# A change to a kernel

A Trainium2 kernel in raw Bass. Each change is traced through the code before it is run; then its result is given, and at the end why.

## The inputs

From the reference program:

~~~python
D_MODEL = 1024
BATCH = 1
SEQ = 256
DEPTH = 1
N_META = 16
EPS = 1e-6
MLA_HEADS = 8
Q_LORA = 384
KV_LORA = 256
QK_NOPE = 64
QK_ROPE = 32
V_DIM = 64
ROPE_BASE = 10000.0
Q_BLOCK = 128
LRU_WIDTH = D_MODEL
LRU_BLOCKS = 8
LRU_BW = LRU_WIDTH // LRU_BLOCKS
CONV_WIDTH = 4
LRU_C = 8.0
N_EXPERTS = 32
TOP_K = 4
D_FF = D_MODEL
SWIGLU_ALPHA = 1.702
SWIGLU_LIMIT = 7.0
EXPERT_BLOCK = 128
OFF_CQ = 0
OFF_CKV = OFF_CQ + Q_LORA
OFF_KR = OFF_CKV + KV_LORA
OFF_RX = OFF_KR + QK_ROPE
OFF_RG = OFF_RX + LRU_WIDTH
OFF_GATE = OFF_RG + LRU_WIDTH
D_IN = OFF_GATE + 2 * D_MODEL
kernel_name = 'hybrid_mla_rglru_moe_meta'
_drawn_inputs = setup_inputs
def setup_inputs(seed: int = 0) -> dict:
    key = jax.random.key(seed)
    ks = jax.random.split(key, 32)
    f32 = jnp.float32
    def nrm(k, shape, scale):
        return jax.random.normal(k, shape, f32) * scale
    def gain(k, shape):
        return 1.0 + 0.01 * jax.random.normal(k, shape, f32)
    L = DEPTH
    a0 = jax.random.uniform(ks[13], (L, LRU_WIDTH), f32, 0.9, 0.999)
    return {
        'x': nrm(ks[0], (BATCH, SEQ, D_MODEL), 1.0),
        'meta_tokens': nrm(ks[1], (N_META, D_MODEL), 1.0),
        'norm_mix_g': gain(ks[2], (L, D_MODEL)),
        'w_in': nrm(ks[3], (L, D_MODEL, D_IN), D_MODEL ** -0.5),
        'b_gate': nrm(ks[4], (L, 2 * D_MODEL), 0.02),
        'q_norm_g': gain(ks[5], (L, Q_LORA)),
        'w_uq': nrm(ks[6], (L, Q_LORA, MLA_HEADS * (QK_NOPE + QK_ROPE)), Q_LORA ** -0.5),
        'kv_norm_g': gain(ks[7], (L, KV_LORA)),
        'w_ukv': nrm(ks[8], (L, KV_LORA, MLA_HEADS * (QK_NOPE + V_DIM)), KV_LORA ** -0.5),
        'w_ao': nrm(ks[9], (L, MLA_HEADS * V_DIM, D_MODEL), (MLA_HEADS * V_DIM) ** -0.5),
        'conv_w': nrm(ks[10], (L, CONV_WIDTH, LRU_WIDTH), CONV_WIDTH ** -0.5),
        'conv_b': nrm(ks[11], (L, LRU_WIDTH), 0.02),
        'w_rg_a': nrm(ks[12], (L, LRU_BLOCKS, LRU_BW, LRU_BW), LRU_BW ** -0.5),
        'b_rg_a': nrm(ks[14], (L, LRU_WIDTH), 0.02),
        'w_rg_x': nrm(ks[15], (L, LRU_BLOCKS, LRU_BW, LRU_BW), LRU_BW ** -0.5),
        'b_rg_x': nrm(ks[16], (L, LRU_WIDTH), 0.02),
        'rg_lambda': jnp.log(a0) - jnp.log1p(-a0),
        'w_ro': nrm(ks[17], (L, LRU_WIDTH, D_MODEL), LRU_WIDTH ** -0.5),
        'w_out': nrm(ks[18], (L, D_MODEL, D_MODEL), D_MODEL ** -0.5),
        'norm_ffn_g': gain(ks[19], (L, D_MODEL)),
        'w_router': nrm(ks[20], (L, D_MODEL, N_EXPERTS), D_MODEL ** -0.5),
        'b_router': nrm(ks[21], (L, N_EXPERTS), 0.01),
        'w_up': nrm(ks[22], (L, N_EXPERTS, D_MODEL, 2 * D_FF), D_MODEL ** -0.5),
        'b_up': nrm(ks[23], (L, N_EXPERTS, 2 * D_FF), 0.02),
        'w_down': nrm(ks[24], (L, N_EXPERTS, D_FF, D_MODEL), D_FF ** -0.5),
        'b_down': nrm(ks[25], (L, N_EXPERTS, D_MODEL), 0.02),
        'norm_final_g': gain(ks[26], (D_MODEL,)),
    }
def setup_inputs(seed=0):
    import zlib
    import numpy as np
    out = dict(_drawn_inputs(seed))
    spreads = {}
    factors = {'b_gate': 3.245,
     'q_norm_g': 4.503,
     'kv_norm_g': 3.686,
     'b_rg_a': 33.802,
     'b_rg_x': 13.977,
     'b_up': 5.218,
     'b_down': 20.99,
     'norm_final_g': 176.431,
     'conv_b': 3.084,
     'norm_ffn_g': 3.097,
     'b_router': 4.33}
    for name, (base, spread) in spreads.items():
        noise = np.random.default_rng([zlib.crc32(name.encode()), seed]).standard_normal(out[name].shape)
        drawn = base * np.exp(spread * noise) if base else spread * noise
        out[name] = __import__('jax').numpy.asarray(drawn.astype(out[name].dtype))
    for name, factor in factors.items():
        out[name] = (out[name] * factor).astype(out[name].dtype)
    return out
~~~

## The kernel

This version passes the check below. Parts that the changes do not touch are left out, as marked.

~~~python
import math
from contextlib import ExitStack
import numpy as np
import concourse.bass as bass
from concourse import mybir
F32 = mybir.dt.float32
I32 = mybir.dt.int32
ALU = mybir.AluOpType
ACT = mybir.ActivationFunctionType
AX_X = mybir.AxisListType.X
P = 128
D = 1024
# ... lines 13 to 23 left out
E = 32
# ... lines 25 to 33 left out
KT = D // P
QT = Q_LORA // P
KVT = KV_LORA // P
# ... lines 37 to 43 left out
SLOTS = 16
SLOT = 2048
CAP = 64
BLOCKS = SEQ // CAP
# ... lines 48 to 51 left out
HALVED = (0, 1, 2, 4, 5, 6, 7, 10, 11)
SECOND_HALVED = (6, 7, 8, 9, 10, 11)
UNITS_E = PER_EXPERT // SPAN
# ... lines 55 to 75 left out
def constants():
# ... lines 77 to 95 left out
    b[:, slice(*CB["slot_id"])] = np.arange(P) % CAP + 1
    n = np.arange(NCOL)
    b[:, slice(*CB["pick"])] = (n[None, :] % E == np.arange(P)[:, None] % E)
    b[:, slice(*CB["block_base"])] = CAP * (n // E)
    return a, b
def mixer_loads():
# ... lines 102 to 107 left out
    for g, kind in enumerate(("gr", "ro")):
# ... lines 109 to 115 left out
LOAD_AT = {(kind, a): n for n, (kind, a, w) in enumerate(LOADS)}
def landings(n):
    return sum(1 for j in range(n % SLOTS, n + 1, SLOTS) if j and LOADS[j][0] != "sum")
MIX_LANDINGS = [landings(M0 - SLOTS + (s - M0) % SLOTS) for s in range(SLOTS)]
def load_width(kind, w):
    return {"in": KT * w, "gr": 4 * w, "ro": 4 * w, "sum": 0, "uq": QT * w, "ukv": KVT * w, "ao": 4 * w, "out": 4 * w, "gates": 4 * P}[kind]
def pack_mixer(g):
    packed = np.zeros((M0, P, SLOT), np.float32)
    for n, (kind, a, w) in enumerate(LOADS):
        if kind == "sum":
            continue
# ... lines 127 to 145 left out
def layer(nc, x_in, xT_in, vec_in, ca_in, cb_in, w_mix, b_gate,
          w_router, b_router, w_exp, b_up, b_down, norm_final_g, out):
    with ExitStack() as ctx:
# ... lines 149 to 152 left out
        ring = sb("ring", [P, SLOTS, SLOT])
# ... lines 154 to 159 left out
        ps = ctx.enter_context(nc.psum_tensor("ps", [P, 8, 512], F32))
        at = [0]
        def view(n, start=None):
            a = at[0] if start is None else start
            if start is None:
# ... lines 165 to 191 left out
        S = view(2 * 2 * KEYS, gel_at + KT * SEQ + 128).rearrange("p (k c t) -> p k c t", k=2, c=2)
# ... lines 193 to 208 left out
        UNIT = SPAN * SLOT
        LATE = SPARE + 4 * UNIT
# ... lines 211 to 213 left out
        seventh = view(SLOT, LATE)
# ... lines 215 to 220 left out
        sel = view(2 * CAP, LATE + 4608).rearrange("p (b t) -> p b t", b=2)
        selm = view(TT * E, LATE + 4608 + CAP).rearrange("p (i e) -> p i e", i=TT)
# ... lines 223 to 225 left out
        actT2 = view(512, LATE + 4736).rearrange("p (j t) -> p j t", j=4)
# ... lines 227 to 241 left out
        w12_22 = view(SLOT, SPARE + UNIT + SLOT).rearrange("p (k n) -> p k n", k=4)
        w21_11 = view(SLOT, SPARE + 2 * UNIT).rearrange("p (k n) -> p k n", k=4)
        w11_22 = view(SLOT, SPARE + 3 * UNIT).rearrange("p (k n) -> p k n", k=4)
# ... lines 245 to 287 left out
        bdn = RING[3][:, SLOT + 1536:2 * SLOT]
# ... lines 289 to 331 left out
        slot_loaded = [sem(f"slot_loaded{s}") for s in range(SLOTS)]
        unit_loaded = [sem(f"unit{r}_loaded") for r in range(2 * UNITS_E)]
# ... lines 334 to 386 left out
        turn2_done, turn2_ready, y2_ready, last_scat = (
            sem(n) for n in ("turn2_done", "turn2_ready", "y2_ready", "last_scat"))
        f_sumsq, f_std, f_rs, gained, fin_dve, fin_act, out_stored = (
            sem(n) for n in ("f_sumsq", "f_std", "f_rs", "gained", "fin_dve", "fin_act", "out_stored"))
# ... lines 391 to 401 left out
        JOB = {job: n for n, job in enumerate(jobs)}
# ... lines 403 to 408 left out
        def _(spe):
            spe.dma_start(vec[:, :], vec_in[:, :]).then_inc(vec_in_s, 16)
            for c in range(4):
                q = SLOT // 4
                spe.dma_start(ring[:, 0, q * c:q * c + q], w_mix[0, :, q * c:q * c + q]).then_inc(head_in[c], 16)
            for n, (kind, a, w) in enumerate(LOADS):
                s = n % SLOTS
                if n == 0:
                    spe.wait_ge(head_in[1], 16)
                    continue
                if kind == "sum":
                    continue
                if n >= SLOTS:
                    spe.wait_ge(weights_used, n - SLOTS + 1)
                used = load_width(kind, w)
                spe.dma_start(ring[:, s, 0:used], w_mix[n, :, 0:used]).then_inc(slot_loaded[s], 16)
                if n == 5:
                    for k in range(TT):
                        spe.dma_start(X[:, k, :], x_in[0, P * k:P * k + P, :]).then_inc(x_in_s, 16)
            def fetch(n, c):
                r = UNITS_E * (n % 2) + c
                spe.dma_start(RING[r], w_exp[n, c // 2, :, UNIT * (c % 2):UNIT * (c % 2) + UNIT]).then_inc(unit_loaded[r], 16)
            def fetch_half(n, c, h):
                r = UNITS_E * (n % 2) + c
                a = UNIT * (c % 2) + SLOT * h
                spe.dma_start(RING[r][:, SLOT * h:SLOT * h + SLOT], w_exp[n, c // 2, :, a:a + SLOT]).then_inc(unit_loaded[r], 16)
            for c in range(6):
                spe.wait_ge(weights_used, M0 - SLOTS + SPAN * (c + 1))
                if c == 3:
                    fetch_half(0, 3, 0)
                    spe.dma_start(RING[3][:, SLOT:SLOT + 1536], w_exp[2, 1, :, UNIT + SLOT:UNIT + SLOT + 1536]).then_inc(ahead_in, 16)
                else:
                    fetch(0, c)
                if c == 2:
                    fetch_half(1, 0, 0)
            fetch_half(1, 5, 1)
            spe.wait_ge(recT_done, 4)
            fetch_half(1, 0, 1)
            fetch_half(1, 1, 0)
            spe.wait_ge(product_done, 1)
            fetch_half(1, 1, 1)
            spe.wait_ge(product_done, 2)
            fetch_half(1, 4, 0)
            spe.wait_ge(product_done, 3)
            fetch_half(1, 5, 0)
            for h in range(4):
                spe.wait_ge(weights_used, M0 - 4 + h + 1)
                fetch_half(1, 2 + h // SPAN, h % SPAN)
            fetch_half(1, 4, 1)
            spe.wait_ge(h_sumsq, TT + 1)
            spe.wait_ge(logT_done, TT)
            spe.dma_start(seventh, w_exp[0, 1, :, UNIT + SLOT:UNIT + 2 * SLOT]).then_inc(seventh_in, 16)
            paired_up = [(2, c) for c in range(4)] + [(3, c) for c in range(4)] + [(2, 4), (2, 5), (3, 4), (3, 5)]
            for at, (n, c) in enumerate(paired_up + [(n, c) for n in range(4, 8) for c in range(UNITS_E)]):
                r = UNITS_E * (n % 2) + c
                used = M0 + SPAN * at
                if n == 2 and c == 3:
                    spe.wait_ge(weights_used, used + 1)
                    fetch_half(n, c, 0)
                elif n < 4 and r in HALVED:
                    for h in range(SPAN):
                        spe.wait_ge(weights_used, used + h + 1)
                        fetch_half(n, c, h)
                    if n == 3 and c == 0:
                        spe.wait_ge(gpickT_done, 1)
                        spe.dma_start(bdn, w_exp[2, 1, :, UNIT + SLOT + 1536:UNIT + 2 * SLOT]).then_inc(ahead_in, 16)
                else:
                    spe.wait_ge(weights_used, used + SPAN)
                    fetch(n, c)
            def fetch_pair(it, u, p):
                spe.dma_start(PAIR[3 * (u % 2) + p], w_exp[it * UNROLL + (u + 8), p, :, :])\
                   .then_inc(pair_loaded[3 * (u % 2) + p], 16)
            with spe.Fori(0, PAIRED) as it:
                for u in range(UNROLL):
                    for p in range(3):
                        spe.wait_ge(weights_used, it * (UNROLL * PER_EXPERT) + (M0 + PER_EXPERT * (u + 6) + 4 * (p + 1)))
                        fetch_pair(it, u, p)
            for n, c in [(E - 4, c) for c in range(UNITS_E)] + [(E - 3, c) for c in range(UNITS_E)] \
                    + [(E - 2, c) for c in range(4)] + [(E - 1, c) for c in range(4)]:
                spe.wait_ge(weights_used, M0 + PER_EXPERT * (n - 2) + SPAN * (c + 1))
                fetch(n, c)
            def fetch_part(r, n, t, lo, hi):
                a = SLOT * (t % 2)
                return spe.dma_start(RING[r][:, a + lo:a + hi], w_exp[n, 2, :, SLOT * t + lo:SLOT * t + hi])
            for t in range(4):
                spe.wait_ge(weights_used, M0 + PER_EXPERT * (E - 4) + KT + t + 1)
# ... lines 495 to 505 stand in the diff
                with spe.Fori(0, BLOCKS - 1) as j:
                    with spe.Fori(0, E) as e:
                        spe.wait_ge(weights_used, j * (E * PER_EXPERT) + e * PER_EXPERT + (M0 + E * PER_EXPERT))
                        for c in range(UNITS_E):
                            spe.dma_start(RING[c], w_exp[e, c // 2, :, UNIT * (c % 2):UNIT * (c % 2) + UNIT])\
                               .then_inc(slot_loaded[c], 16)
                spe.wait_ge(more_done, (BLOCKS - 1) * E + 1)
            spe.wait_ge(gather_done, E)
            spe.dma_start(gfin, norm_final_g.rearrange("(a d) -> a d", a=1).broadcast_to([P, D])).then_inc(gfin_in, 16)
            for i, c, ready, count in ((0, 0, fin_dve, 1), (0, 1, fin_dve, 2), (1, 0, fin_dve, 3)):
                spe.wait_ge(ready, count)
                spe.dma_start(out[0, P * i:P * i + P, 512 * c:512 * c + 512], fin[:, i, 512 * c:512 * c + 512])\
                   .then_inc(out_stored, 16)
            spe.wait_ge(out_stored, 16 * 2 * TT)
        @block.tensor
        def _(pe):
            owed = [0]
            def settle(ins):
                if owed[0]:
                    ins.then_inc(weights_used, owed[0])
                    owed[0] = 0
            def slot_of(n):
                return n % SLOTS
            def wait_load(n):
                s = slot_of(n)
                pe.wait_ge(slot_loaded[s], 16 * landings(n))
            def wslot(n, k):
                return ring[:, slot_of(n), :].rearrange("p (k n) -> p k n", k=k)
            load_at = {}
            for n, (kind, a, w) in enumerate(LOADS):
                load_at[(kind, a)] = n
            def begin(job):
                n = JOB[job]
                if n >= 3:
                    pe.wait_ge(proj_read, n - 2)
                return n % 3
            def in_cols(c):
                for (kind, a), n in load_at.items():
                    if kind == "in" and a <= c < a + LOADS[n][2]:
                        return n, c - a, LOADS[n][2]
            def project(job, c, width, lo, hi, part=0, last=False, rows=xnT):
                n, o, w = in_cols(c)
                wait_load(n)
                b = begin(job)
                wv = ring[:, slot_of(n), 0:KT * w].rearrange("p (k n) -> p k n", k=KT)
                for k in range(KT):
                    ins = nc.tensor.matmul(ps[part:part + width, b, 0:hi - lo], wv[:, k, o:o + width],
                                           rows[:, k, lo:hi], start=(k == 0), stop=(k == KT - 1))
                    if k == 0:
                        settle(ins)
                ins.then_inc(proj_done, 1)
                if last:
                    owed[0] += 1
            def keep_clock(bank, n):
                for _ in range(n):
                    nc.tensor.matmul(ps[:, bank, 0:P], ones, ones, start=True, stop=True)
            pe.wait_ge(consts_set, 1)
            keep_clock(0, 10)
            Q = T // 4
            def token_sums(lo, hi):
                for k in range(lo, hi):
                    if k % 2 == 0:
                        pe.wait_ge(xsq_act, k // 2 + 1)
                    for q in range(4):
                        ins = nc.tensor.matmul(ps[32 * q:32 * q + 32, 7, 0:Q], ones[:, 0:32], xsq[:, k, Q * q:Q * q + Q],
                                               start=(k == 0), stop=(k == KT - 1))
                return ins
            wv = wslot(load_at[("in", 0)], KT)
            for k in range(KT):
                if k == 2:
                    token_sums(0, 4)
                if k == 6:
                    token_sums(4, KT).then_inc(xsum_done, 1)
                if k % 2 == 0:
                    pe.wait_ge(head_in[k // 2], 16)
                pe.wait_ge(xw_ready, k + 1)
                for i in range(2):
                    ins = nc.tensor.matmul(ps[:, i, 0:SEQ], wv[:, k, P * i:P * i + P], xw[:, k, N_META:T],
# ... lines 584 to 599 left out
            wv = ring[:, slot_of(n), 0:KT * w].rearrange("p (k n) -> p k n", k=KT)
            for k in range(KT):
                q = ROPE * (k % 4)
                ins = nc.tensor.matmul(ps[q:q + ROPE, b, 0:T], wv[:, k, o:o + ROPE], xnT[:, k, :], start=(k < 4), stop=(k >= 4))
# ... lines 604 to 619 left out
            for t in range(6):
# ... lines 621 to 623 left out
                wv = ring[:, slot_of(n), 0:QT * 384].rearrange("p (k n) -> p k n", k=QT)
                for k in range(QT):
                    ins = nc.tensor.matmul(ps[:, b, 0:SEQ], wv[:, k, P * (t % 3):P * (t % 3) + P], cq[:, k, :],
# ... lines 627 to 635 left out
            wv = wslot(n, KVT)
            for g in range(HEADS // 2):
                b = begin(("k", g))
                for k in range(KVT):
                    for c in range(2):
                        h = 2 * g + c
                        ins = nc.tensor.matmul(ps[NOPE * c:NOPE * c + NOPE, b, 0:T], wv[:, k, P * h:P * h + NOPE],
# ... lines 643 to 655 left out
            for t in range(2):
                b = begin(("v", t))
                for k in range(KVT):
                    ins = nc.tensor.matmul(ps[:, b, :].rearrange("p (h d) -> p h d", h=HEADS),
                                           ckv[:, k, N_META + P * t:N_META + P * t + P],
                                           wv[:, k, :].rearrange("p (h d) -> p h d", h=HEADS)[:, :, NOPE:P],
# ... lines 662 to 664 left out
            for c in range(2):
                for k in range(KVT):
                    for g in range(4):
                        h = 2 * g + c
                        ins = nc.tensor.matmul(ps[32 * g:32 * g + 32, b, VD * c:VD * c + VD],
                                               ckvm[:, k, c, :, :].rearrange("p c j -> p (c j)"),
                                               wv[:, k, P * h + NOPE:P * h + P], start=(k == 0), stop=(k == KVT - 1))
            ins.then_inc(proj_done, 1)
            owed[0] += 1
            def attention_step(s):
# ... lines 675 to 701 left out
                if 1 <= s <= NU:
# ... lines 703 to 706 left out
                    for c in range(2):
                        for j, at in enumerate((N_META, KEYS0 + N_META, KEYS0 + N_META + P)):
# ... lines 709 to 713 left out
            def lru_gates(p):
                n = load_at[("gates", 2 * p)]
                wait_load(n)
                wv = ring[:, slot_of(n), 0:4 * P].rearrange("p (g k n) -> p g k n", g=2, k=2)
                for g, name in ((0, "ra"), (1, "ri")):
                    for k in range(2):
# ... lines 720 to 722 left out
                        ins = nc.tensor.matmul(ps[:, b, 0:T], wv[:, g, k, :], xc[:, k, :], start=True, stop=True)
# ... lines 724 to 756 left out
            for g in range(2):
                n = load_at[("ao", 512 * g)]
                wait_load(n)
                wv = wslot(n, 4)
                for i in range(4):
                    b = branch_begin()
                    for k in range(4):
                        ins = nc.tensor.matmul(ps[:, b, 0:SEQ], wv[:, k, P * i:P * i + P], oT[:, k, :],
# ... lines 765 to 870 left out
            def up_bias(par, lo=0, hi=4):
                for q in range(lo, hi):
                    c, b = q % 2, q // 2
                    nc.tensor.matmul(ps[CAP * c:CAP * c + CAP, b, :], sel[E * q:E * q + E, par, :],
# ... lines 875 to 897 left out
            def scatter(i, rows, turned):
                for c in range(2):
                    ins = nc.tensor.matmul(ps[:, 4 + 2 * i + c, :], turned[CAP * c:CAP * c + CAP, i, :],
                                           rows[CAP * c:CAP * c + CAP, :], start=False, stop=True,
                                           skip_group_check=True)
                return ins
            def up(u, unit_of, at_start, between, own_last=False):
                for k in range(KT):
# ... lines 906 to 912 left out
                    for q in range(4):
                        c, b = q % 2, q // 2
                        ins = nc.tensor.matmul(ps[CAP * c:CAP * c + CAP, b, :], xeT[:, k, CAP * (u % 2):CAP * (u % 2) + CAP],
# ... lines 916 to 924 left out
            def down_step(wd, t, turned, bank):
                wv = wd.rearrange("p (k n) -> p k n", k=2)
                for k in range(2):
                    f = 2 * t + k
                    g, j = f // 4, f % 4
                    for c in range(2):
                        ins = nc.tensor.matmul(ps[CAP * c:CAP * c + CAP, bank, :], turned[:, j, CAP * g:CAP * g + CAP],
                                               wv[:, k, 512 * c:512 * c + 512], start=(f == 0), stop=(f == 7))
                return ins
            def down(n, unit_of):
                for t in range(4):
# ... lines 936 to 939 left out
                    ins = down_step(wd[:, SLOT * (t % 2):SLOT * (t % 2) + SLOT], t, actT, 3)
                    ins.then_inc(weights_used, 1)
            def alone(n):
                landings = 1 if n < 2 else 1 + min(n, 8) // 2 + (n >= E - 2)
                def unit_of(c):
                    r = UNITS_E * (n % 2) + c
                    halves = (n >= 1 and r in SECOND_HALVED) + (n >= 2 and r in HALVED)
                    pe.wait_ge(unit_loaded[r], 16 * (landings + halves))
# ... lines 948 to 1024 left out
            def down_bias(i):
                for c in range(2):
                    ins = nc.tensor.matmul(ps[:, 4 + 2 * i + c, :], gpickT[CAP * c:CAP * c + E, i, :],
                                           bdn[CAP * c:CAP * c + E, :], start=False, stop=True, skip_group_check=True)
# ... lines 1029 to 1038 left out
                if k == 3:
                    pe.wait_ge(gpickT_ready, 1)
                    pe.wait_ge(act_ready, 1)
                    turn_act()
            up(1, second, lambda k: None, second_between)
            down(0, alone(0))
            pe.wait_ge(hidden_read, 2)
            up_bias(0)
            pe.wait_ge(y_ready, 2)
            pe.wait_ge(gpickT_ready, 1)
            scatter(0, y, gpickT)
            scatter(1, y, gpickT)
            pe.wait_ge(route_ready, 2)
            turn_route(2).then_inc(gpickT_done, 1)
            pe.wait_ge(gpickT_ready, 2)
            pe.wait_ge(act_ready, 2)
            turn_act()
            for t in range(4):
                if t < 2:
                    pe.wait_ge(actT_ready, 3 + t)
                if t % SPAN == 0:
                    wd = second(4 + t // SPAN)
                down_step(wd[:, SLOT * (t % 2):SLOT * (t % 2) + SLOT], t, actT, 3).then_inc(weights_used, 1)
                if t == 1:
                    pe.wait_ge(pick_ready, 4)
                    gather(0, 2).then_inc(gather_done, 1)
                if t == 2:
                    pe.wait_ge(xeT_ready, 3)
                    gather(1, 2).then_inc(gather_done, 1)
            for n in range(2, 8, 2):
                even(n, alone(n))
                odd(n + 1, alone(n + 1))
            with pe.Fori(0, PAIRED) as it:
                for u in range(UNROLL):
                    n = it * UNROLL + (u + 8)
                    if u % 2 == 0:
                        even(n, paired(it, u))
                    else:
                        odd(n, paired(it, u))
            even(E - 4, alone(E - 4))
            odd(E - 3, alone(E - 3))
            pe.wait_ge(flag_ready, 1)
            over = pe.value_load(flag_i[0:1, 0:1], min_val=0, max_val=1)
            a, z = E - 2, E - 1
            def last_start(k):
                if k % 4 == 0:
                    pe.wait_ge(xeT_ready, a + (k // 4 + 1))
            up(0, alone(a), last_start, lambda k: None)
            pe.wait_ge(y_ready, a + 1)
            pe.wait_ge(gpickT_ready, a)
            scatter(0, y, gpickT)
            scatter(1, y, gpickT)
            pe.wait_ge(route_ready, a + 1)
            turn_route(2).then_inc(gpickT_done, 1)
            pe.wait_ge(hidden_read, a + 1)
            up_bias(1)
            pe.wait_ge(gpickT_ready, a + 1)
            pe.wait_ge(act_ready, a + 1)
            turn_act()
            up(1, alone(z), lambda k: None, lambda k: None)
            pe.wait_ge(gpickT_ready, a + 1)
            pe.wait_ge(actT_ready, 2 * a + 2)
            def part(r, t):
                return RING[r + t // 2][:, SLOT * (t % 2):SLOT * (t % 2) + SLOT]
            for t in range(2):
                pe.wait_ge(slot_loaded[12 + t], 16 * MIX_LANDINGS[12 + t] + 16)
                ins = down_step(part(4, t), t, actT, 3)
            ins.then_inc(weights_used, SPAN)
            pe.wait_ge(act_ready, z + 1)
            for j in range(4):
                ins = nc.tensor.transpose(ps[:, 2, P * j:P * j + P], hl[:, P * j:P * j + P], ident)
            ins.then_inc(actT_done, 2)
            pe.wait_ge(route_ready, z + 1)
            turn_route(0).then_inc(turn2_done, 1)
            for t in range(2, 4):
                pe.wait_ge(slot_loaded[12 + t], 16 * MIX_LANDINGS[12 + t] + 16)
                ins = down_step(part(4, t), t, actT, 3)
# ... lines 1116 to 1133 stand in the diff
            pe.wait_ge(y2_ready, 1)
            for i in range(TT):
                scatter(i, y2, gpickT2).then_inc(last_scat, 1)
            with pe.If(over > 0):
                with pe.Fori(0, BLOCKS - 1) as j:
                    with pe.Fori(0, E) as e:
                        n = j * E + e + E
                        pe.wait_ge(route_ready, n + 1)
                        up_bias(0)
                        gather(0, 3)
                        gather(1, 2).then_inc(gather_done, 1)
                        pe.wait_ge(xeT_ready, n + 1)
                        turn_route(2).then_inc(gpickT_done, 1)
                        def again(c):
                            pe.wait_ge(slot_loaded[c], j * (16 * E) + e * 16 + (16 * MIX_LANDINGS[c] + 16))
                            return RING[c]
                        up(0, again, lambda k: None, lambda k: None)
                        pe.wait_ge(act_ready, n + 1)
                        turn_act()
                        pe.wait_ge(gpickT_ready, n)
                        down(n, again)
                        pe.wait_ge(y_ready, n + 1)
                        scatter(0, y, gpickT)
                        scatter(1, y, gpickT).then_inc(more_done, 1)
        @block.scalar
        def _(act):
            for c in range(4):
                act.dma_start(xT[:, 2 * c:2 * c + 2, :], xT_in[:, 2 * c:2 * c + 2, :]).then_inc(xT_in_s[c], 16)
            act.wait_ge(consts_set, 1)
            nc.scalar.activation(dummy[:, 0:1], dummy[:, 0:1], ACT.Exp)
            act.wait_ge(softplus_in, 1)
            nc.scalar.activation(sp[:, 0:8], sp[:, 0:8], ACT.Exp, scale=-1.0).then_inc(sp_exp, 1)
            for c in range(4):
                act.wait_ge(xT_in_s[c], 16)
                nc.scalar.activation(xsq[:, 2 * c:2 * c + 2, :], xT[:, 2 * c:2 * c + 2, :], ACT.Square).then_inc(xsq_act, 1)
            act.dma_start(ca[:, P:NCA], ca_in[:, P:]).then_inc(const_in, 16)
            nc.scalar.activation(dummy[:, 1:2], dummy[:, 1:2], ACT.Sqrt)
            act.wait_ge(xsum_done, 1)
            nc.scalar.activation(rx_std, ps[:, 7, 0:T // 4], ACT.Sqrt, bias=epsc, scale=1.0 / D).then_inc(xstd_done, 1)
            def read(job):
                n = JOB[job]
                kind, i = job
                b = n % 3
                act.wait_ge(proj_done, n + 1)
                if kind == "cq":
                    ins = nc.scalar.activation(cq[:, i, :], ps[:, b, 0:SEQ], ACT.Copy)
                elif kind == "ckv":
                    ins = nc.scalar.activation(ckv[:, i, :], ps[:, b, 0:T], ACT.Copy)
                elif kind == "kr":
                    ins = nc.scalar.activation(krope, ps[:, b, 0:T], ACT.Copy)
                elif kind == "rx":
                    if i == 0:
                        act.wait_ge(xs_read, 1)
                    if i >= 2:
                        act.wait_ge(conv_ready, i - 1)
                    ins = nc.scalar.activation(rxp[:, i % 2, CONV - 1:], ps[:, b, 0:T], ACT.Copy)
                elif kind == "q":
                    if i % 3 == 2:
                        ins = nc.scalar.activation(qrope[:, i // 3, :], ps[:, b, 0:SEQ], ACT.Copy)
                    else:
                        h = 4 * (i // 3) + 2 * (i % 3)
                        nc.scalar.activation(qh[0:NOPE, h, :], ps[0:NOPE, b, 0:SEQ], ACT.Copy)
                        ins = nc.scalar.activation(qh[0:NOPE, h + 1, :], ps[NOPE:P, b, 0:SEQ], ACT.Copy)
                elif kind == "k":
                    nc.scalar.activation(kh[0:NOPE, 2 * i, :], ps[0:NOPE, b, 0:T], ACT.Copy)
                    ins = nc.scalar.activation(kh[0:NOPE, 2 * i + 1, :], ps[NOPE:P, b, 0:T], ACT.Copy)
                elif kind == "v":
                    if i < 2:
                        ins = nc.scalar.activation(vtok[:, i, :], ps[:, b, :], ACT.Copy)
                    else:
                        for g in range(4):
                            ins = nc.scalar.activation(vmeta[:, P * g:P * g + P], ps[32 * g:32 * g + 32, b, 0:P], ACT.Copy)
                elif kind == "rg":
                    if i >= 2:
                        act.wait_ge(gelu_free, i // 2)
                    nc.scalar.activation(ug[:, i % 2, :], ps[:, b, 0:SEQ], ACT.Square)
                    ins = nc.scalar.activation(xg[:, i % 2, :], ps[:, b, 0:SEQ], ACT.Copy)
# ... lines 1211 to 1302 left out
            for c in range(2):
                act.dma_start(bdn[CAP * c:CAP * c + E, :], b_down[0, :, 512 * c:512 * c + 512]).then_inc(bdn_in, 16)
# ... lines 1305 to 1354 left out
            act.wait_ge(gateT_done, 1)
            read_route(gpickT, 3).then_inc(y_ready, 1)
            def even(n):
                act.wait_ge(glu_ready, n + 1)
                nc.scalar.activation(sg, hg, ACT.Sigmoid, scale=ALPHA).then_inc(sig_done, 1)
                act.wait_ge(gpickT_done, n + 1)
                read_route(gpickT, 2).then_inc(gpickT_ready, 1)
                read_act(n, actT, (3, 2), (0, 0))
                act.wait_ge(weights_used, n * PER_EXPERT + (M0 + PER_EXPERT))
                nc.scalar.activation(y, ps[:, 3, :], ACT.Copy).then_inc(y_ready, 1)
            def odd(n):
                act.wait_ge(gpickT_done, n + 1)
                read_route(gpickT, 2).then_inc(gpickT_ready, 1)
                act.wait_ge(glu_ready, n + 1)
                nc.scalar.activation(sg, hg, ACT.Sigmoid, scale=ALPHA).then_inc(sig_done, 1)
                for h in range(2):
                    act.wait_ge(gather_done, n + (h + 2))
                    read_gather(h, 3 - h).then_inc(xeT_ready, 1)
                read_act(n, actT, (3, 2), (0, 0))
                act.wait_ge(weights_used, n * PER_EXPERT + (M0 + PER_EXPERT))
                nc.scalar.activation(y, ps[:, 3, :], ACT.Copy).then_inc(y_ready, 1)
            act.wait_ge(glu_ready, 1)
            nc.scalar.activation(sg, hg, ACT.Sigmoid, scale=ALPHA).then_inc(sig_done, 1)
            act.wait_ge(gpickT_done, 1)
            read_route(gpickT, 2).then_inc(gpickT_ready, 1)
            read_act(0, actT, (3, 2), (0, 0))
            act.wait_ge(glu_ready, 2)
            nc.scalar.activation(sg, hg, ACT.Sigmoid, scale=ALPHA).then_inc(sig_done, 1)
            act.wait_ge(weights_used, M0 + 2 * KT + 4)
            nc.scalar.activation(y, ps[:, 3, :], ACT.Copy).then_inc(y_ready, 1)
            act.wait_ge(gpickT_done, 2)
            read_route(gpickT, 2).then_inc(gpickT_ready, 1)
            read_act(1, actT, (3, 2), (0, 0))
            for h in range(2):
                act.wait_ge(gather_done, 3 + h)
                read_gather(h, 2).then_inc(xeT_ready, 1)
            act.wait_ge(weights_used, M0 + 2 * PER_EXPERT)
            nc.scalar.activation(y, ps[:, 3, :], ACT.Copy).then_inc(y_ready, 1)
            with act.Fori(0, (E - 4) // UNROLL) as it:
                for u in range(0, UNROLL, 2):
                    even(it * UNROLL + (u + 2))
                    odd(it * UNROLL + (u + 3))
            act.wait_ge(flag_ready, 1)
            over = act.value_load(flag_i[0:1, 0:1], min_val=0, max_val=1)
            a, z = E - 2, E - 1
            act.wait_ge(glu_ready, a + 1)
            nc.scalar.activation(sg, hg, ACT.Sigmoid, scale=ALPHA).then_inc(sig_done, 1)
            act.wait_ge(gpickT_done, a + 1)
            read_route(gpickT, 2).then_inc(gpickT_ready, 1)
            read_act(a, actT, (3, 2), (0, 0))
            act.wait_ge(glu_ready, z + 1)
            nc.scalar.activation(sg, hg, ACT.Sigmoid, scale=ALPHA).then_inc(sig_done, 1)
            read_act(z, actT2, (2, 2), (0, 256))
            act.wait_ge(turn2_done, 1)
            read_route(gpickT2, 0).then_inc(turn2_ready, 1)
            act.wait_ge(weights_used, M0 + E * PER_EXPERT - 2 * SPAN)
            nc.scalar.activation(y, ps[:, 3, :], ACT.Copy).then_inc(y_ready, 1)
            with act.If(over > 0):
                with act.Fori(0, BLOCKS - 1) as j:
                    with act.Fori(0, E) as e:
                        n = j * E + e + E
                        act.wait_ge(gather_done, n + 1)
                        for h in range(2):
                            ins = read_gather(h, 3 - h)
                        ins.then_inc(xeT_ready, 1)
                        act.wait_ge(gpickT_done, n)
                        read_route(gpickT, 2).then_inc(gpickT_ready, 1)
                        act.wait_ge(glu_ready, n + 1)
                        nc.scalar.activation(sg, hg, ACT.Sigmoid, scale=ALPHA).then_inc(sig_done, 1)
                        read_act(n, actT, (3, 2), (0, 0))
                        act.wait_ge(weights_used, n * PER_EXPERT + (M0 + PER_EXPERT))
                        nc.scalar.activation(y, ps[:, 3, :], ACT.Copy).then_inc(y_ready, 1)
                act.wait_ge(more_done, (BLOCKS - 1) * E + 1)
            nc.scalar.activation(rs2[:, 0:1], rs2[:, 0:1], ACT.Sqrt)
            act.wait_ge(last_scat, 1)
            nc.scalar.activation(junk.rearrange("p (c n) -> p c n", c=2), ps[:, 4:6, :], ACT.Square,
                                 accum_out=ssf[:, 0:1]).then_inc(f_sumsq, 1)
# ... lines 1432 to 1442 stand in the diff
            act.dma_start(out[0, P:2 * P, 512:1024], fin[:, 1, 512:1024]).then_inc(out_stored, 16)
        @block.vector
        def _(dve):
            chain = [0]
            def link(ins):
                chain[0] += 1
                ins.then_inc(dve_chain, 1)
                dve.wait_ge(dve_chain, chain[0])
            V = nc.vector
            V.memset(dummy, 1.0)
            V.memset(epsc, EPS)
            V.memset(ones, 1.0).then_inc(consts_set, 1)
            link(V.memset(spread, 0.0))
            for q in range(4):
                ins = V.memset(spread[32 * q:32 * q + 1, :], 1.0)
            dve.wait_ge(vec_in_s, 16)
            lam = vec[:, VEC_AT["rg_lambda"]:VEC_AT["rg_lambda"] + 8]
            link(V.tensor_scalar(sp[:, 8:16], lam, -1.0, None, ALU.mult))
            V.tensor_tensor(sp[:, 0:8], sp[:, 8:16], lam, ALU.max).then_inc(softplus_in, 1)
            for k in range(KT):
                if k % 2 == 0:
                    dve.wait_ge(xT_in_s[k // 2], 16)
                V.tensor_scalar(xw[:, k, :], xT[:, k, :], v("norm_mix_g", k), None, ALU.mult).then_inc(xw_ready, 1)
            V.tensor_scalar(hba, vec[:, VEC_AT["b_rg_a"]:VEC_AT["b_rg_a"] + 8], 0.5, None, ALU.mult)
            V.tensor_scalar(hbx, vec[:, VEC_AT["b_rg_x"]:VEC_AT["b_rg_x"] + 8], 0.5, None, ALU.mult)
            V.tensor_scalar(hbg, vec[:, VEC_AT["b_gate"]:VEC_AT["b_gate"] + 16], 0.5, None, ALU.mult)
            dve.wait_ge(xstd_done, 1)
            V.reciprocal(rx_std, rx_std).then_inc(rstd_ready, 1)
            dve.wait_ge(rstd_done, 1)
            dve.wait_ge(xw_ready, KT)
            rstd = ps[:, 3:7, 0:T // 4]
            for k in range(KT):
                V.tensor_tensor(xnT[:, k, :].rearrange("p (q t) -> p q t", q=4),
                                xw[:, k, :].rearrange("p (q t) -> p q t", q=4), rstd, ALU.mult).then_inc(xn_ready, 1)
            ex = eps_x.rearrange("p (q t) -> p q t", q=4)
            V.reciprocal(ex, rstd)
            dve.wait_ge(xn_ready, KT)
            V.memset(rxp[:, :, 0:CONV - 1], 0.0).then_inc(xs_read, 1)
            link(V.memset(ckvm.rearrange("p k v c j -> p (k v c j)"), 0.0))
            dve.wait_ge(proj_read, JOB[("cq", QT - 1)] + 1)
            link(V.tensor_tensor(sqq, cq, cq, ALU.mult))
            link(V.tensor_tensor(sqq[:, 0, :], sqq[:, 0, :], sqq[:, 1, :], ALU.add))
            V.tensor_tensor(sqq[:, 0, :], sqq[:, 0, :], sqq[:, 2, :], ALU.add).then_inc(lora_sq, 1)
            dve.wait_ge(sp_exp, 1)
            link(V.tensor_scalar(sp[:, 16:24], sp[:, 0:8], 2.0, None, ALU.add))
            link(V.reciprocal(sp[:, 16:24], sp[:, 16:24]))
            link(V.tensor_tensor(sp[:, 16:24], sp[:, 0:8], sp[:, 16:24], ALU.mult))
            link(V.tensor_tensor(sp[:, 0:8], sp[:, 16:24], sp[:, 16:24], ALU.mult))
            link(V.tensor_scalar(sp[:, 24:32], sp[:, 0:8], 1.0 / 17, 1.0 / 15, ALU.mult, ALU.add))
            for d in (13, 11, 9, 7, 5, 3, 1):
                link(V.tensor_tensor(sp[:, 24:32], sp[:, 24:32], sp[:, 0:8], ALU.mult))
                link(V.tensor_scalar(sp[:, 24:32], sp[:, 24:32], 1.0 / d, None, ALU.add))
            link(V.tensor_tensor(sp[:, 24:32], sp[:, 24:32], sp[:, 16:24], ALU.mult))
            link(V.tensor_scalar(sp[:, 8:16], sp[:, 8:16], 0.0, None, ALU.max))
            link(V.scalar_tensor_tensor(out=sp[:, 24:32], in0=sp[:, 24:32], scalar=2.0, in1=sp[:, 8:16],
                                        op0=ALU.mult, op1=ALU.add))
            V.tensor_scalar(hc, sp[:, 24:32], -LRU_C / 2, None, ALU.mult)
            V.tensor_scalar(hc2, sp[:, 24:32], -LRU_C, None, ALU.mult)
            V.tensor_scalar(nhc, sp[:, 24:32], LRU_C / 2, None, ALU.mult).then_inc(hc_ready, 1)
            dve.wait_ge(proj_read, JOB[("ckv", KVT - 1)] + 1)
            link(V.tensor_tensor(sqk, ckv, ckv, ALU.mult))
            V.tensor_tensor(sqk[:, 0, :], sqk[:, 0, :], sqk[:, 1, :], ALU.add).then_inc(lora_sq, 1)
            def conv(i):
                k = i % 2
                dve.wait_ge(proj_read, JOB[("rx", i)] + 1)
                if k == 0 and i >= 2:
                    dve.wait_ge(proj_done, JOB[("ri", i - 1)] + 1)
                    dve.wait_ge(lru_arg, i // 2)
                link(V.tensor_scalar(xc[:, k, :], rxp[:, k, 3:3 + T], v("conv_w", 8 * 3 + i), v("conv_b", i),
                                     ALU.mult, ALU.add))
                for w in (2, 1, 0):
                    ins = V.scalar_tensor_tensor(out=xc[:, k, :], in0=rxp[:, k, w:w + T], scalar=v("conv_w", 8 * w + i),
                                                 in1=xc[:, k, :], op0=ALU.mult, op1=ALU.add)
                    if w:
                        link(ins)
                ins.then_inc(conv_ready, 1)
            dve.wait_ge(xs_read, 1)
# ... lines 1520 to 1619 left out
            def loaded(kind, a):
                n = LOAD_AT[(kind, a)]
                dve.wait_ge(slot_loaded[n % SLOTS], 16 * landings(n))
# ... lines 1623 to 1751 left out
            def pick_tokens(n):
                for i in range(TT):
                    for u in range(2):
                        ins = V.tensor_scalar(pick[i][:, u, :], slot_id[:, 0:CAP], posm[:, i, bass.ds(n + u, 1)], rs2[:, i:i + 1],
# ... lines 1756 to 1762 left out
            def select(n, par):
                return V.tensor_scalar(sel[:, par, :], ones[:, 0:CAP], pick_e[:, bass.ds(n, 1)], None, ALU.mult)
# ... lines 1765 to 1775 left out
            def rank_pick(i, bank):
# ... lines 1777 to 1779 left out
                for u in range(2):
                    ins = V.tensor_scalar(pick[i][:, u, :], slot_id[:, 0:CAP], rank[:, i, u:u + 1], rs2[:, i:i + 1],
# ... lines 1782 to 1787 left out
            V.tensor_scalar(sel[:, 0, :], ones[:, 0:CAP], pick_e[:, 0:1], None, ALU.mult)\
# ... lines 1789 to 1855 left out
            link(V.tensor_scalar(cmax[:, 1:2], cmax[:, 0:1], CAP + 0.5, None, ALU.is_gt))
# ... lines 1857 to 1917 left out
            V.tensor_tensor(fin[:, 1, 512:1024], ps[:, 7, :], gfin[:, 512:1024], ALU.mult).then_inc(gained, 1)
# ... lines 1919 to 1931 left out
def kernel(**inputs):
# ... lines 1933 to 1942 left out
    units = np.concatenate([up.reshape(E, KT // SPAN, P, SPAN * SLOT), down.reshape(E, 4 // SPAN, P, SPAN * SLOT)],
                           axis=1).reshape(E * UNITS_E, P, SPAN * SLOT)
    arrays["w_exp"] = np.ascontiguousarray(
        units.reshape(E, 3, 2, P, SPAN * SLOT).transpose(0, 1, 3, 2, 4)).reshape(E, 3, P, 2 * SPAN * SLOT)
# ... lines 1947 to 1956 left out
~~~

## The check

Each version is built for the chip and then run in the instruction-level simulator with its race detector on. The run must end, and the outputs must be finite and agree with the reference within bounds. A version can fail by a data race, a semaphore race, a deadlock, NaN or inf, wrong values, a read of memory that it has not written, or a refusal by the build. The simulator fills memory that was never written with NaN and refuses most reads of bytes that still belong to an earlier tile. The race detector takes semaphore waits and drains, with what follows from them, as order. Queue order serves between TensorE's matmuls and transposes, except in the row-tile case below; on another engine it does not order a compute instruction's write after an earlier compute instruction's read, whatever the distance. It also counts as data races, when nothing orders them, two engines on one PSUM bank and 32-partition quadrant, reads included; two matmuls from different row tiles of one tiling mode into one bank and quadrant; and two Pool instructions in which different Q7 cores both read or both write the same 16 partitions, the cores being counted from each operand's start partition. A wait on an engine's compute instruction covers its earlier compute instructions. Most reads of SBUF or PSUM bytes last written under another tensor's name are refused, padding included.

## Change 1, to the kernel above

~~~diff
--- before.py
+++ after.py
@@ -495,11 +495,11 @@
                 fetch_part(4 + t // 2, E - 2, t, 0, SLOT).then_inc(slot_loaded[12 + t], 16)
             for t in range(4):
                 spe.wait_ge(weights_used, M0 + PER_EXPERT * (E - 3) + KT + t + 1)
-                if t < 3:
-                    fetch_part(10 + t // 2, E - 1, t, 0, SLOT).then_inc(slot_loaded[8 + t], 16)
+                if t < 2:
+                    fetch_part(10, E - 1, t, 0, SLOT).then_inc(slot_loaded[8 + t], 16)
                 else:
-                    fetch_part(11, E - 1, t, 0, SLOT // 2).then_inc(slot_loaded[11], 16)
-                    fetch_part(11, E - 1, t, SLOT // 2, SLOT).then_inc(slot_loaded[7], 16)
+                    fetch_part(11, E - 1, t, 0, SLOT // 2).then_inc(slot_loaded[8 + t], 16)
+                    fetch_part(11, E - 1, t, SLOT // 2, SLOT).then_inc(slot_loaded[4 + t], 16)
             spe.wait_ge(flag_ready, 1)
             over = spe.value_load(flag_i[0:1, 0:1], min_val=0, max_val=1)
             with spe.If(over > 0):
@@ -1116,18 +1116,18 @@
             ins.then_inc(weights_used, SPAN)
             pe.wait_ge(hidden_read, z + 1)
             pe.wait_ge(actT_ready, 2 * z + 2)
-            for t in range(3):
+            for t in range(2):
                 pe.wait_ge(slot_loaded[8 + t], 16 * MIX_LANDINGS[8 + t] + 16)
                 down_step(part(10, t), t, actT2, 1)
                 if t == 0:
                     pe.wait_ge(y_ready, z + 1)
                     scatter(0, y, gpickT)
-            wv = part(10, 3).rearrange("p (k n) -> p k n", k=2)
-            for k, s in ((0, 11), (1, 7)):
+            for t, k, s in ((2, 0, 10), (2, 1, 6), (3, 0, 11), (3, 1, 7)):
+                wv = part(10, t).rearrange("p (k n) -> p k n", k=2)
                 pe.wait_ge(slot_loaded[s], 16 * MIX_LANDINGS[s] + 16)
                 for c in range(2):
-                    ins = nc.tensor.matmul(ps[CAP * c:CAP * c + CAP, 1, :], actT2[:, 2 + k, CAP:2 * CAP],
-                                           wv[:, k, 512 * c:512 * c + 512], start=False, stop=(k == 1))
+                    ins = nc.tensor.matmul(ps[CAP * c:CAP * c + CAP, 1, :], actT2[:, 2 * (t - 2) + k, CAP:2 * CAP],
+                                           wv[:, k, 512 * c:512 * c + 512], start=False, stop=(t == 3 and k == 1))
             ins.then_inc(weights_used, 2 * SPAN)
             scatter(1, y, gpickT)
             pe.wait_ge(turn2_ready, 1)
@@ -1432,11 +1432,11 @@
             act.wait_ge(f_sumsq, 1)
             nc.scalar.activation(rsf[:, 0:1], ssf[:, 0:1], ACT.Sqrt, bias=epsc, scale=1.0 / D).then_inc(f_std, 1)
             act.wait_ge(last_scat, TT)
-            act.wait_ge(gained, 1)
             nc.scalar.activation(junk.rearrange("p (c n) -> p c n", c=2), ps[:, 6:8, :], ACT.Square,
                                  accum_out=ssf[:, 1:2]).then_inc(f_sumsq, 1)
             act.wait_ge(f_sumsq, 2)
             nc.scalar.activation(rsf[:, 1:2], ssf[:, 1:2], ACT.Sqrt, bias=epsc, scale=1.0 / D).then_inc(f_std, 1)
+            act.wait_ge(gained, 1)
             act.wait_ge(f_rs, 2)
             nc.scalar.activation(fin[:, 1, 512:1024], fin[:, 1, 512:1024], ACT.Copy, scale=rsf[:, 1:2]).then_inc(fin_act, 1)
             act.wait_ge(fin_act, 1)
~~~

### Trace

1. The hunks, in order.
 - SP queue, expert E-1 down weights: `if t < 3` becomes `if t < 2`. Parts t=2 and t=3 both go to RING[11] as two half-loads each, on `slot_loaded[8 + t]` and `slot_loaded[4 + t]`.
 - PE queue, last down product: `down_step` now covers t=0,1. A flattened loop over (2,0,10), (2,1,6), (3,0,11), (3,1,7) writes PSUM bank 1 from `actT2` and RING[11].
 - ACT queue, final norm: `act.wait_ge(gained, 1)` moves from before the second `ACT.Square` (PSUM banks 6 and 7) to after the second `ACT.Sqrt`.

2. Do the loads land where they are read? `fetch_part(r, n, t, lo, hi)` uses `a = SLOT * (t % 2)`.
 - t=0: RING[10][0:2048]. t=1: RING[10][2048:4096].
 - t=2: RING[11][0:1024] on semaphore 10, and RING[11][1024:2048] on semaphore 6.
 - t=3: RING[11][2048:3072] on semaphore 11, and RING[11][3072:4096] on semaphore 7.
 The source is `w_exp[n, 2, :, SLOT*t+lo : SLOT*t+hi]`, so t=2 reads columns 4096 to 5120 and then 5120 to 6144. The old single load covered the same bytes. The call for t=0,1 names 10 directly, which equals the old `10 + t // 2`. The loads agree.

3. Is each half read under its own semaphore? `part(10, t)` is `RING[10 + t // 2]` at `SLOT * (t % 2)`. For t=2 that is RING[11][0:2048], viewed as k=2 rows of 1024. k=0 is [0:1024], guarded by s=10; k=1 is [1024:2048], guarded by s=6. For t=3 the guards are 11 and 7. All four pairs match the loads.

4. Are the semaphore values right? Each of slots 6, 7, 8, 9, 10 and 11 receives exactly one extra 16 here, and the wait is `16 * MIX_LANDINGS[s] + 16`. `MIX_LANDINGS[6]` comes from the same formula as the one for 7, and it gives the landings up to the last mixer load using slot 6.
 Could the new increment of `slot_loaded[6]` satisfy an older wait on it? The printed increment follows `wait_ge(weights_used, M0 + PER_EXPERT * (E - 3) + KT + t + 1)`. The PE reaches that count only after consuming every mixer load, so the PE's earlier waits on slot 6 have passed. A DVE wait from `loaded(kind, a)` belongs to the mixer, ahead of the expert work that feeds this count.
 The overflow loop increments `slot_loaded[c]` for c in 0..5 only, if UNITS_E is 6. That size follows from `w_exp[n, c // 2, ...]` with three rows of two units. Semaphores 6 and 10 are outside the loop. Closed by that range.

5. Is the arithmetic of the product preserved? `down_step` uses f = 2t+k, g = f//4, j = f%4, with operand `turned[:, j, CAP*g : CAP*g+CAP]`.
 - t=2: f=4,5 gives g=1, j=0,1. The new index `2 * (t - 2) + k` gives 0,1 with CAP:2*CAP.
 - t=3: f=6,7 gives j=2,3. The new index gives 2,3.
 The accumulation starts at f==0, inside `down_step` for t=0, and the loop uses `start=False` throughout. `stop` is true only at t=3, k=1, for both c. `scatter(0, y, gpickT)` still comes at t==0 and writes banks 4 and 5, not bank 1. The operands are the same kinds as before, and each output is a 64-partition half of one bank.

6. Is RING[11] free when the new loads start? The wait before the t=2 pair is `weights_used >= M0 + PER_EXPERT*(E-3) + KT + 3`. It is the same wait that the old whole load of t=2 had, and the destination is the same half unit. `ins.then_inc(weights_used, 2 * SPAN)` still sits on the last matmul, so the total is unchanged. SP's overflow wait on `M0 + E * PER_EXPERT` still covers these reads. The first two hunks close.

7. The third hunk. The ACT queue is now:
 `act.wait_ge(last_scat, TT)`
 `nc.scalar.activation(junk..., ps[:, 6:8, :], ACT.Square, accum_out=ssf[:, 1:2]).then_inc(f_sumsq, 1)`
 `act.wait_ge(f_sumsq, 2)`, the Sqrt, then `act.wait_ge(gained, 1)`.
 On the DVE: `V.tensor_tensor(fin[:, 1, 512:1024], ps[:, 7, :], gfin[:, 512:1024], ALU.mult).then_inc(gained, 1)`.
 Both instructions read bank 7 on all 128 partitions. The Trainium skill's PSUM page says that ScalarE and VectorE on one bank and quadrant collide even when both only read. The check counts that as a data race. The question is what orders the pair.

8. Is the Square ordered after the multiply? Its nearest remaining waits are `last_scat >= 2` and, earlier on the queue, `f_sumsq >= 1`. `last_scat` is incremented by the PE: `scatter(i, y2, gpickT2).then_inc(last_scat, 1)`. The i=1 scatter writes bank 7 itself (4 + 2*1 + 1), so the multiply, which needs the finished sum, has to follow it. `last_scat` therefore cannot imply that the multiply is done. `f_sumsq` is ACT's own increment. The old `gained` wait was the printed edge, and it now stands behind the Square.

9. Is the multiply ordered after the Square instead? The DVE waits before it are in lines left out, but the previous version bounds them. There the Square waited for `gained >= 1`. A multiply that waited for `f_sumsq >= 2`, for the second `f_std`, or for anything later from ACT would have formed a cycle, and that version ran to its end. The diff does not touch those DVE lines, so no edge runs from the Square to the multiply. At most the multiply follows the first Square or first Sqrt, which leaves the second Square free to run beside it.

10. Does the moved wait still protect `fin`? The later Copy rewrites `fin[:, 1, 512:1024]`, after both `gained >= 1` and `f_rs >= 2`, so that SBUF pair stays ordered. Deadlock is not introduced, because the wait moved later on its queue and the DVE multiply waits on nothing past it. The values would be unchanged if reads did not collide. The remaining fault is the bank.

11. Weighing. The split of the down weights is consistent in bytes, semaphore counts and indices. Removing the order before the second Square leaves ACT reading banks 6 and 7 while DVE may read bank 7, in all four quadrants, with no semaphore path either way. The missing edge holds on every schedule, since the unseen DVE waits cannot supply it. No other fault was found, so the forecast is that the race detector reports a PSUM bank conflict between the ACT Square and the DVE multiply on bank 7.

Verdict before the run: it fails with a data race (chance of passing: 4 in 100).

### Result

The version failed with a data race.

~~~text
PsumBankConflict: PSUM bank conflict (core 0): Activation READ(ps) and the earlier DVE READ(ps) both use PSUM bank 7, partitions 0-31, and nothing orders them: the earlier instruction is DVE instruction #613 and engine Activation is only synchronized with DVE instructions through #612.
Prior Instruction I-4515 : DVE TensorTensor wait:S[last_scat]>=2 out=[dt.float32@ring_set+17920:[[32768, 128], [1, 512]]] in=[dt.float32@ps_set+3584:[[4096, 128], [1, 512]], dt.float32@work_set+18976:[[22944, 128], [1, 512]]] op=AluOpType.mult  update:S[gained]++1
Current Instruction I-3485 : ACT Activation wait:S[last_scat]>=2 out=[dt.float32@ring_set+20480:[[32768, 128], [1, 1024]], dt.float32@small_set+152:[[160, 128], [1, 1]]] in=[dt.float32@ps_set+3072:[[4096, 128], [1, 1024]], 0, 1, 0] func=ActivationFunctionType.Square  update:S[f_sumsq]++1
~~~

## Trying a fix

Steps 8 and 9 found this fault. The message's DVE instruction #613 is the multiply that increments `gained`, Activation is synchronized only through #612, and the second Square reads `ps_set+3072`, banks 6 and 7. The wait on `gained` has to stand before that Square again.

~~~diff
--- before.py
+++ after.py
@@ -1433,9 +1433,9 @@
             nc.scalar.activation(rsf[:, 0:1], ssf[:, 0:1], ACT.Sqrt, bias=epsc, scale=1.0 / D).then_inc(f_std, 1)
             act.wait_ge(last_scat, TT)
+            act.wait_ge(gained, 1)
             nc.scalar.activation(junk.rearrange("p (c n) -> p c n", c=2), ps[:, 6:8, :], ACT.Square,
                                  accum_out=ssf[:, 1:2]).then_inc(f_sumsq, 1)
             act.wait_ge(f_sumsq, 2)
             nc.scalar.activation(rsf[:, 1:2], ssf[:, 1:2], ACT.Sqrt, bias=epsc, scale=1.0 / D).then_inc(f_std, 1)
-            act.wait_ge(gained, 1)
             act.wait_ge(f_rs, 2)
             nc.scalar.activation(fin[:, 1, 512:1024], fin[:, 1, 512:1024], ACT.Copy, scale=rsf[:, 1:2]).then_inc(fin_act, 1)
~~~

With `gained >= 1` ahead of the Square, the DVE read of bank 7 is complete before ACT reads banks 6 and 7, and the later Copy over `fin` stays covered by the same wait. The ACT queue is then as it was in the passing version, so no cycle arises. The remaining risk is a fault in the split down loads that this message hid; their bytes, counts and indices agree in steps 2 to 6. Chance of passing: 92 in 100.

The patched version passed the check.

The run confirms that restoring the wait clears the conflict, and that the split of the last down weights passes with it; neither of those two hunks was tested alone, and the patched version was not run on a chip. The patch cures the fault with no order beyond that of the kernel before the change. It gives up the third hunk whole: the second Square and its Sqrt can no longer run ahead of the multiply.

## Why change 1 failed

The deciding rule is that two engines on one PSUM bank and 32-partition quadrant conflict when nothing orders them, reads included. It stands in the check's text and in the Trainium skill's PSUM page. Before the change, `act.wait_ge(gained, 1)` ahead of the Square protected the pair, because `gained` is incremented when the multiply completes. The shared wait on `last_scat` orders both reads after the scatter, but not against each other.

A chip would be exposed too: the skill's PSUM page reports that overlapping ScalarE and VectorE reads on one bank and quadrant raise `PSUM_COLLISION`, mostly with wrong data. Whether these two would overlap in time on a chip was not run.

The trace in hindsight. The forecast of the trace was right. Steps 7 to 9 decided it and hold. Step 9 inferred the absence of a reverse edge from the old version having run without a deadlock; the message agrees with it, since the wait printed on the multiply is `last_scat` at 2.

Steps 2 to 6 carry the split loads. In step 4, each of slots 6 to 11 does receive one extra 16: 8 and 9 from t=0,1, then 10 and 6, then 11 and 7. The indices of step 5 recount to j=0,1 and then j=2,3. The failing run stopped at the bank conflict and could not vouch for the values of these loads. The patched version keeps them unchanged and passed, which agrees with those steps.

To carry over. When a wait is moved past an instruction that reads or writes PSUM, check whether it was the only order between that access and another engine's access to the same bank and quadrant, since two reads conflict there as well.
